# A change to a kernel

A Trainium2 kernel in Tile. Each change is traced through the code before it is run; then its result is given, and at the end why.

## The inputs

From the reference program:

~~~python
D_MODEL = 1024
BATCH = 1
SEQ = 1024
DEPTH = 2
N_MIXERS = 2
N_ATTN_LAYERS = (DEPTH + 1) // 2
N_HGRN_LAYERS = DEPTH // 2
ATTN_HEAD_DIM = 64
ATTN_HEADS = D_MODEL // ATTN_HEAD_DIM
DILATED_PATTERNS = ((128, 1), (512, 4), (2048, 16))
N_GROUPS = len(DILATED_PATTERNS)
ROPE_THETA = 10000.0
HGRN_EXPAND = 128
HGRN_HEADS = D_MODEL // HGRN_EXPAND
HGRN_DK = HGRN_EXPAND
HGRN_DV = D_MODEL // HGRN_HEADS
HGRN_CHUNK = 64
D_FF = 4 * D_MODEL
LN_EPS = 1e-5
RMS_EPS = 1e-6
DEEPNORM_ALPHA = (2 * DEPTH) ** 0.25
DEEPNORM_BETA = (8 * DEPTH) ** -0.25
kernel_name = 'hybrid_dilated_attn_hgrn2_deepnorm'
F32 = jnp.float32
_drawn_inputs = setup_inputs
def setup_inputs(seed: int = 0) -> dict:
    key = jax.random.key(seed)
    ks = jax.random.split(key, 13)
    d_attn_in = N_GROUPS * 3 * ATTN_HEADS * ATTN_HEAD_DIM
    d_attn_out = ATTN_HEADS * ATTN_HEAD_DIM
    d_hgrn_in = 2 * HGRN_HEADS * HGRN_DK + HGRN_HEADS * HGRN_DV
    d_hgrn_out = HGRN_HEADS * HGRN_DV
    nrm = lambda k, shape, scale: jax.random.normal(k, shape, F32) * scale
    return {
        'x': nrm(ks[0], (BATCH, SEQ, D_MODEL), 1.0),
        'attn_w_in': nrm(ks[1], (N_ATTN_LAYERS, D_MODEL, d_attn_in), D_MODEL ** -0.5),
        'attn_w_out': nrm(ks[2], (N_ATTN_LAYERS, d_attn_out, D_MODEL), d_attn_out ** -0.5 * DEEPNORM_BETA),
        'hgrn_w_in': nrm(ks[3], (N_HGRN_LAYERS, D_MODEL, d_hgrn_in), D_MODEL ** -0.5),
        'hgrn_w_out': nrm(ks[4], (N_HGRN_LAYERS, d_hgrn_out, D_MODEL), d_hgrn_out ** -0.5 * DEEPNORM_BETA),
        'hgrn_norm_g': 1.0 + nrm(ks[5], (N_HGRN_LAYERS, d_hgrn_out), 0.02),
        'lb_logits': nrm(ks[6], (DEPTH, HGRN_HEADS * HGRN_DK), 0.1),
        'ln_mix_g': 1.0 + nrm(ks[7], (DEPTH, D_MODEL), 0.02),
        'ln_mix_b': nrm(ks[8], (DEPTH, D_MODEL), 0.02),
        'ln_ffn_g': 1.0 + nrm(ks[9], (DEPTH, D_MODEL), 0.02),
        'ln_ffn_b': nrm(ks[10], (DEPTH, D_MODEL), 0.02),
        'ffn_w_up': nrm(ks[11], (DEPTH, D_MODEL, D_FF), D_MODEL ** -0.5),
        'ffn_w_down': nrm(ks[12], (DEPTH, D_FF, D_MODEL), D_FF ** -0.5 * DEEPNORM_BETA),
    }
def setup_inputs(seed=0):
    import zlib
    import numpy as np
    out = dict(_drawn_inputs(seed))
    spreads = {}
    factors = {'hgrn_norm_g': 60.239, 'lb_logits': 8.0}
    for name, (base, spread) in spreads.items():
        noise = np.random.default_rng([zlib.crc32(name.encode()), seed]).standard_normal(out[name].shape)
        drawn = base * np.exp(spread * noise) if base else spread * noise
        out[name] = __import__('jax').numpy.asarray(drawn.astype(out[name].dtype))
    for name, factor in factors.items():
        out[name] = (out[name] * factor).astype(out[name].dtype)
    return out
~~~

## The kernel

This version passes the check below. Parts that the changes do not touch are left out, as marked.

~~~python
import math
from contextlib import ExitStack
import concourse.bass as bass
import concourse.tile as tile
from concourse import mybir
from concourse.masks import make_identity
from concourse._compat import with_exitstack
F32 = mybir.dt.float32
F32R = mybir.dt.float32r
U8 = mybir.dt.uint8
AF = mybir.ActivationFunctionType
ALU = mybir.AluOpType
AX = mybir.AxisListType
P = 128
D = 1024
S = 1024
NK = D // P
HD = 64
NPAIR = 8
DIL = (1, 4, 8)
GORD = (2, 1, 0)
NG = 3
FF = 4096
NFF = FF // P
ALPHA = 4 ** 0.25
LN_EPS = 1e-5
RMS_EPS = 1e-6
CH = 64
NCH = S // CH
NSLOT = 49
NPRE = 2
PREA = 3
SPILL = (6, 5)
NKA = (6, 7)
EARLY = (2, 0)
NAHEAD = 8
NSTAY = 4
LATE = (2, 2, 2, 1)
LOADUP = 6
SPLITUP = 3
SPLITAH = 5
HOLD = 5
LOADDN = 8
SPLITDN = 2
SPLIT3 = 4
SHIFT = 4
AHEADDN = 4
LOADW = 8
SPLITW = 5
KEEP = (9, 11, 13, 15, 17, 19, 23)
NMIX = 7
VISITS = {(2, 1): ((3, 8), (10, 13), (15, 18)), (0, 2): ((3, 6), (8, 11), (13, 18)),
          (1, 0): ((3, 6), (8, 11), (12, 15), (17, 20))}
VISITS_END = {(2, 1): ((3, 7), (10, 13), (14, 17)), (0, 2): ((5, 8), (9, 12), (13, 18)),
              (1, 0): ((6, 9), (10, 12), (13, 15), (16, 18))}
ROPE = {(2, 1): (((-5, -3, -2, -1), (4, 7, 7, 8)), ((-2, 0, 1, 2), (5, 8, 9, 9))),
        (0, 2): (((-5, -3, -2, -1), (4, 7, 8, 8)), ((-2, 0, 1, 2), (5, 10, 11, 11))),
        (1, 0): (((-5, -3, -2, -1), (4, 8, 8, 8)), ((-2, 0, 1, 2), (5, 10, 11, 11)))}
ROPE_END = {(0, 2): (((-3, -1, 0, 0), (3, 4, 5, 5)), ((-1, 1, 2, 3), (4, 7, 8, 9))),
            (1, 0): (((-4, -2, -2, -1), (3, 5, 6, 6)), ((-1, 3, 4, 4), (4, 7, 8, 9)))}
MIXING = (3, 4, 7, 8, 9, 11, 12)
MIXING_LATE = (4, 5, 11, 12, 13, 14, 15)
MIXING_HELD = (7, 8, 11, 12, 13, 14, 15)
MIXING_END = (3, 4, 5, 6, 7, 8, 9)
MIXED = (14, 17)
# ... lines 66 to 90 left out
):
    nc = tc.nc
    cp = ctx.enter_context(tc.tile_pool(name="cp", bufs=1))
    up = ctx.enter_context(tc.tile_pool(name="up", bufs=NSLOT))
    wp = ctx.enter_context(tc.tile_pool(name="wp", bufs=4))
    sp = ctx.enter_context(tc.tile_pool(name="sp", bufs=4))
    ps = ctx.enter_context(tc.tile_pool(name="ps", bufs=1, space=bass.MemoryType.PSUM))
    dp = ctx.enter_context(tc.tile_pool(name="dp", bufs=1, space=bass.MemoryType.DRAM))
    def U(name, dt=F32):
        return up.tile([P, 1024], dt, name=name, tag="u")
    def bank(tag, name):
        return ps.tile([P, 512], F32, name=name, tag=tag, bufs={"mm": 3, "s": 2, "pt": 2, "o": 1}[tag])
    def small(shape, name, bufs=4, dt=F32):
        return sp.tile(shape, dt, name=name, tag=name, bufs=bufs)
    act = nc.scalar.activation
    class in_order:
        def __init__(self, engines, loose=()):
            self.engines, self.loose = engines, loose
        def __enter__(self):
            self.first = len(nc.cur_bb.bb.instructions)
        def __exit__(self, *_):
            before = {}
            for i in list(nc.cur_bb.bb.instructions)[self.first:]:
                if i.engine in self.engines and i.name not in self.loose:
                    if i.engine in before:
                        tc.add_manual_dep(i, before[i.engine], mybir.DependencyInfo(
                            mybir.DependencyClass.NoSync, mybir.DependencyReason.DATA), reason="in_order")
                    before[i.engine] = i.name
    nc.scalar.preload_act_table_set("natural_log_exp_and_others")
    ident = cp.tile([P, P], F32, name="ident")
    make_identity(nc, ident)
    eps_ln = cp.tile([P, 1], F32, name="eps_ln")
    nc.gpsimd.memset(eps_ln, LN_EPS)
    eps_rms = cp.tile([P, 1], F32, name="eps_rms")
    nc.gpsimd.memset(eps_rms, RMS_EPS)
    one = cp.tile([P, 1], F32, name="one")
    nc.gpsimd.memset(one, 1.0)
    def split(raw, hi, lo):
        act(hi, raw, AF.Copy)
        nc.vector.tensor_sub(lo, raw, hi.bitcast(F32))
    def w_load(ap, name):
        raw = U(name + "r")
        nc.sync.dma_start(raw, ap)
        hi = U(name + "h", F32R)
        lo = U(name + "l", F32R)
        split(raw, hi, lo)
        return hi, lo
    class XT:
        def __init__(self, name):
            self.hi = [U(name + "h", F32R) for _ in range(NK // 2)]
            self.lo = [U(name + "l", F32R) for _ in range(NK // 2)]
        def h(self, k, c=slice(0, 512)):
            return self.hi[k // 2][:, (k % 2) * 512 + c.start:(k % 2) * 512 + c.stop]
        def l(self, k, c=slice(0, 512)):
            return self.lo[k // 2][:, (k % 2) * 512 + c.start:(k % 2) * 512 + c.stop]
    def new_xT(half, name):
        return XT(name)
    def proj(w, xs):
        wh = w[0].rearrange("p (k c) -> p k c", c=P)
        wl = w[1].rearrange("p (k c) -> p k c", c=P)
        o = bank("mm", "pmm")
        for k in range(NK):
            nc.tensor.matmul(o, wh[:, k], xs.h(k), start=k == 0, stop=False)
            nc.tensor.matmul(o, wh[:, k], xs.l(k), start=False, stop=False)
            nc.tensor.matmul(o, wl[:, k], xs.h(k), start=False, stop=k == NK - 1)
        return o
    def rows(ps_t, a, w, t, dm, ks, start, stop):
        n = len(ks)
        for i, k in enumerate(ks):
            ah, al = a[k]
            wh, wl = w[k][:2]
            c = slice(dm * 512, dm * 512 + 512)
            nc.tensor.matmul(ps_t, ah(t), wh[:, c], start=start and i == 0, stop=False)
            nc.tensor.matmul(ps_t, ah(t), wl[:, c], start=False, stop=False)
            nc.tensor.matmul(ps_t, al(t), wh[:, c], start=False, stop=stop and i == n - 1)
    def bcast_rows(ap, name):
        t = U(name)
        nc.sync.dma_start(t, ap.rearrange("(o d) -> o d", o=1).broadcast_to([P, D]))
        return t
    def ln_math(z, gB, bB, store=None):
        st = small([P, 2, 6], "lnst")
# ... lines 172 to 192 left out
    def z_tr(z):
        out_ = []
        for j in range(2):
            pt = bank("pt", "lnpt")
            for i in range(4):
                k = j * 4 + i
                nc.tensor.transpose(pt[:, i * P:(i + 1) * P], z[:, k * P:(k + 1) * P], ident)
            out_.append(pt)
        return out_
    def put(his, los, src, c, eng=None):
        src = src.rearrange("p (k c) -> p k c", c=P)
        for i in range(2):
            hi = his[i].rearrange("p (k c) -> p k c", c=512)[:, :, c]
            lo = los[i].rearrange("p (k c) -> p k c", c=512)[:, :, c]
            act(hi, src[:, 2 * i:2 * i + 2], AF.Copy)
            (eng or nc.vector).tensor_sub(lo, src[:, 2 * i:2 * i + 2], hi.bitcast(F32))
    def ln_tr(t, z, xs):
        x_ = xs[t // 4]
        c = slice((t % 4) * P, (t % 4) * P + P)
        for j, pt in enumerate(z_tr(z)):
            put(x_.hi[2 * j:2 * j + 2], x_.lo[2 * j:2 * j + 2], pt, c)
    class Fast:
        def __init__(self, name):
            self.name, self.parts, self.raw, self.seen = name, {}, {}, []
        def tiles(self, n):
            if n not in self.parts:
                self.parts[n] = ([U(f"{self.name}{n}h", F32R) for _ in range(2)],
                                 [U(f"{self.name}{n}l", F32R) for _ in range(2)])
            return self.parts[n]
        def h(self, n, k):
            return self.parts[n][0][k // 2][:, (k % 2) * 512:(k % 2) * 512 + 512]
        def l(self, n, k):
            return self.parts[n][1][k // 2][:, (k % 2) * 512:(k % 2) * 512 + 512]
        def keep(self, n, t):
            if (n, t % 4 // 2) not in self.raw:
                self.raw[n, t % 4 // 2] = U(f"{self.name}{n}r")
            return self.raw[n, t % 4 // 2][:, (t % 2) * 512:(t % 2) * 512 + 512]
        def add(self, t, z):
# ... lines 231 to 235 left out
            def scratch(n):
                return wp.tile([P, 512], F32, name=f"fs{n}", tag="p" if n % 2 else "pts")
            def put_(n, src, eng=None):
                put(*self.tiles(n), src, c, eng)
            if half == 0:
# ... lines 241 to 268 left out
            put_("T4", t4)
    def parts_of(src, name):
        t = U(name, F32R)
        split(src, t[:, 0:512], t[:, 512:1024])
        return t
    def attention(pre):
# ... lines 275 to 280 left out
        def block(u, t):
            pr, g = units[u]
            return (g * 3 + t) * NPAIR + pr
        pairs = [[(block(u, 1), block(u, 0)) if kind == "qk" else (block(u + 1, 2), block(u, 2))
                  for kind, u in items] for items in groups]
        ORDERS = ((2, 1, 6, 7, 4, 5, 3), (3, 5, 1, 6, 7, 4, 2))
        seq = [(gi, i, j) for gi in range(len(groups)) for i in ORDERS[gi % 2] for j in range(len(groups[gi]))]
        begin_of = [min(n for n, q in enumerate(seq) if q[0] == gi) for gi in range(len(groups))] + [len(seq)]
        L, R = slice(0, 512), slice(512, 1024)
        xtd = dp.tile([7, 2, P, 2048], F32, name="xtd")
        opT, xr, xc = {}, {}, {}
        def load_x(b):
            half, k0 = int(b[1]) - 1, (int(b[0]) - 1) * 2048
            xr[b] = [U("x" + b) for _ in range(2)]
            for q in range(2):
                nc.sync.dma_start(xr[b][q], xT[half, :, k0 + q * 1024:k0 + (q + 1) * 1024])
        def combine_x(name, x, y, eng):
            xc[name] = [U("x" + name) for _ in range(2)]
            for q in range(2):
                eng.tensor_sub(xc[name][q], x[q], y[q])
        def make_T(i):
# ... lines 302 to 313 left out
            for q in range(2):
# ... lines 315 to 317 left out
                else:
                    split(src[q], hi[q], lo[q])
            return hi, lo
        def keep_T(m):
            for n, part in enumerate(opT[m]):
                for q in range(2):
                    nc.sync.dma_start(xtd[ORDERS[0][m] - 1, n][:, q * 1024:(q + 1) * 1024], part[q].bitcast(F32))
        def get_T(m, n):
# ... lines 326 to 328 left out
            if m < 7:
                if m not in opT:
                    opT[m] = make_T(i)
                return
            if m % 7 == 0 or m == 8:
                opT[m] = opT[m - 1 if m % 7 == 0 else 5]
                return
# ... lines 336 to 341 left out
        def load_w(n):
            if n >= len(seq):
                return
            gi, i, j = seq[n]
            for half in {1: (0,), 2: (0,), 6: (0, 1), 7: (0, 1), 3: (0, 1), 5: (1,), 4: (1,)}[i]:
                if (gi, j, half) not in raw:
                    raw[gi, j, half] = U("w" + "ab"[half])
                    nc.sync.dma_start(raw[gi, j, half], w_attn[pairs[gi][j][half]])
        comb = {}
        def split_w_(n):
# ... lines 352 to 354 left out
            v = nc.vector
            a = [raw[gi, j, half][:, c] if (gi, j, half) in raw else None for half in (0, 1) for c in (L, R)]
            back = gi % 2
            if i == 3 and back:
# ... lines 359 to 372 left out
        def sums(gi, j, a):
            v = nc.vector
            if (gi, j) not in comb:
                t = U("wc")
                comb[gi, j] = t[:, L], t[:, R]
                v.tensor_add(t[:, L], a[2], a[3])
                if gi % 2:
                    return
            s1, s2 = comb[gi, j]
            v.tensor_sub(s2, s1, a[0])
        def back_first(n):
            return n < len(seq) and seq[n][1] == 3 and seq[n][0] % 2
        def sums_ahead(n):
            for k in (n, n + 2):
                if back_first(k):
                    gi, _, j = seq[k]
                    sums(gi, j, [raw[gi, j, half][:, c] for half in (0, 1) for c in (L, R)])
        def high_w(n):
            if n not in srcs:
                return
            src = srcs.pop(n)
            t = H[n] = U("H", F32R)
            act(t[:, L], src, AF.Copy)
            loose.add(nc.cur_bb.bb.instructions[-1].name)
            lows[n] = src
        srcs, lows, loose = {}, {}, set()
        def low_w(n):
            if n in lows:
                v = nc.vector
                v.tensor_sub(H[n][:, R], lows.pop(n), H[n][:, L].bitcast(F32))
        mask = cp.tile([P, 384], F32, name="mask")
        sel = cp.tile([P, NG * P], F32R, name="bsel")
        frow = U("frow", F32R)
        mdram = dp.tile([NPAIR, NG, 2, 2, S], F32, name="mdram")
        def constants():
            nc.sync.dma_start(cosT, cos_t)
            nc.sync.dma_start(sinT, sin_t)
            nc.sync.dma_start(mask, masks)
            selw = wp.tile([P, 512], F32, name="selw", tag="p")[:, :NG * P]
            nc.sync.dma_start(selw, bsel)
            act(sel, selw, AF.Copy)
            nc.gpsimd.memset(frow.bitcast(F32), 0.0)
        def nat(ap, g):
            d = DIL[g]
            return ap if d == 1 else ap.rearrange("p (n r) -> p n r", r=d)
        def cls(tl, g):
            d = DIL[g]
            return tl if d == 1 else tl.rearrange("p (r n) -> p n r", r=d)
        class Inner:
            def __init__(self, u, hold):
                self.pr, self.g = units[u]
                self.u, self.hold = u, hold
                self.chunks = [tuple(range(8))] if self.g == 2 else [(0, 1, 2, 3), (4, 5, 6, 7)]
                self.at_, self.p, self.pt, self.s = {}, {}, {}, {}
                self.sS = small([P, 2, 2, 8], "stats", 4)
            def prev(self, b):
                return (self.g == 0 and b > 0) or (self.g == 1 and b % 2 == 1)
            def halves(self, c):
                bl = self.chunks[c]
                return bl[:len(bl) // 2], bl[len(bl) // 2:]
            def banks(self, c):
                bl = self.chunks[c]
                if self.g == 2:
                    return [bl[k:k + 2] for k in range(0, 8, 2)]
                if self.g == 1:
                    return [(bl[0], bl[2]), (bl[1],), (bl[3],)]
                return [(b,) for b in bl]
            def qk(self, c):
                qT, kT = res[self.u, 0], res[self.u, 1]
                for half, bl in enumerate(self.halves(c)):
                    sb = [bank("pt" if half else "s", "s") for _ in range(2)]
                    o = 0
                    for b in bl:
                        n = 256 if self.prev(b) else 128
                        k0 = (b - 1 if self.prev(b) else b) * P
                        for h in range(2):
                            nc.tensor.matmul(sb[h][:, o:o + n], qT[h * HD:(h + 1) * HD, b * P:(b + 1) * P],
                                             kT[h * HD:(h + 1) * HD, k0:k0 + n], start=True, stop=True,
                                             skip_group_check=True)
                        self.s[b] = [t[:, o:o + n] for t in sb]
                        o += n
                for bl in self.banks(c):
                    t = wp.tile([P, 512], F32, name="p", tag="p")
                    for k, b in enumerate(bl):
                        w = 512 if self.prev(b) else 256
                        self.p[b] = t[:, k * 256:k * 256 + w].rearrange("p (h n) -> p h n", h=2)
                    self.at_[bl] = t
            def soft(self, c, step):
                for b in self.chunks[c][2 * step:2 * step + 2]:
                    prev = self.prev(b)
                    m = mask[:, 0:256] if prev else (mask[:, 256:384] if self.g == 2 else mask[:, 128:256])
                    p, sb = self.p.pop(b), self.s.pop(b)
                    for h in range(2):
                        nc.vector.tensor_tensor_reduce(p[:, h], sb[h], m, -0.125, 3.0e38, op0=ALU.add, op1=ALU.min,
                                                       accum_out=self.sS[:, 0, h, b:b + 1])
                    for h in range(2):
                        act(p[:, h], p[:, h], AF.Exp, bias=self.sS[:, 0, h, b:b + 1], scale=-1.0,
                            accum_out=self.sS[:, 1, h, b:b + 1])
            def ptr(self, c, other=False):
                kept = None
                for k, bl in enumerate(self.banks(c)):
                    p = self.at_.pop(bl)
                    w = 512 if len(bl) == 2 or self.prev(bl[0]) else 256
                    pt = bank("pt" if k in ((1, 2) if other else (2, 3)) else "s", "ppt")
                    for o in range(0, w, P):
                        nc.tensor.transpose(pt[:, o:o + P], p[:, o:o + P], ident)
                    if self.hold:
                        if k % 2 == 0:
                            kept = U("ptk")
                        t = kept[:, k % 2 * 512:k % 2 * 512 + 512]
                    else:
                        t = wp.tile([P, 512], F32, name="pts", tag="pts")
                    act(t[:, :w], pt[:, :w], AF.Copy)
                    for i, b in enumerate(bl):
                        self.pt[b] = t[:, i * 256:]
            def vtrans(self, j, where="o"):
                if j == 0:
                    self.vn = U("vn")
                vT = ep[self.u, "v"]
                pt = bank(where, "vpt")
                for i in range(4):
                    b = j * 4 + i
                    nc.tensor.transpose(pt[:, i * P:(i + 1) * P], vT[:, b * P:(b + 1) * P], ident)
                act(self.vn[:, j * 512:(j + 1) * 512], pt, AF.Copy)
                if j:
                    del ep[self.u, "v"]
            def pv(self, c):
                g, d = self.g, DIL[self.g]
                if ogs[self.pr][g] is None:
                    ogs[self.pr][g] = U("og")
                og = ogs[self.pr][g]
                for b in (4, 5, 6, 7, 0, 1, 2, 3) if g == 2 else self.chunks[c]:
                    if b % 4 == 0:
                        o = bank("pt" if g == 2 and b else "o", "o")
                    t = self.pt.pop(b)
                    nb = 2 if self.prev(b) else 1
                    for i in range(nb):
                        kb = b - nb + 1 + i
                        for h in range(2):
                            nc.tensor.matmul(o[h * HD:(h + 1) * HD, (b % 4) * P:(b % 4 + 1) * P],
                                             self.vn[:, kb * P + h * HD:kb * P + (h + 1) * HD],
                                             t[:, (h * nb + i) * P:(h * nb + i + 1) * P],
                                             start=i == 0, stop=i == nb - 1, skip_group_check=True)
                    if b % 4 == 3:
                        hb = b // 4
                        if d == 1:
                            act(og[:, hb * 512:(hb + 1) * 512], o, AF.Copy)
                        else:
                            r = d // 2
                            act(og.rearrange("p (n r) -> p r n", r=d)[:, hb * r:(hb + 1) * r, :],
                                o.rearrange("p (r n) -> p r n", r=r), AF.Copy)
            def stats(self):
                pt = bank("o", "mpt")
                nc.tensor.transpose(pt[:32, 0:P], self.sS.rearrange("p w a b -> p (w a b)"), ident)
                self.sr = small([32, P], "sr", 2)
                act(self.sr, pt[:32, 0:P], AF.Copy)
            def stats_out(self):
                nc.gpsimd.dma_start(mdram[self.pr, self.g].rearrange("w h (b q) -> (w h b) q", q=P), self.sr)
        def stats_in(pr, g):
            ml_, md, d = ml[pr], mdram[pr, g], DIL[g]
            if d == 1:
                nc.gpsimd.dma_start(ml_[:, :, 0, :], md.rearrange("w h (i n) -> (h i) w n", n=P))
                return
            for w in range(2):
                for h in range(2):
                    nc.gpsimd.dma_start(
                        ml_[8 * h:8 * h + 8, w, g, :].rearrange("i (r n) -> i r n", r=d),
                        md[w, h].rearrange("(r i n) -> i r n", r=d, i=8))
        def combine(pr, ml, frow):
            def cv(tl, g):
                d = DIL[g]
                return tl if d == 1 else tl.rearrange("p (r n) -> p n r", r=d)
            m = ml[:, 0]
            l = ml[:, 1]
            v = nc.vector
            mn = small([16, P], "mn", 1)
            v.tensor_tensor(nat(mn, 1), nat(m[:, 0], 1), cv(m[:, 1], 1), op=ALU.min)
            v.tensor_tensor(nat(mn, 2), nat(mn, 2), cv(m[:, 2], 2), op=ALU.min)
            for g in range(NG):
                v.tensor_sub(cv(m[:, g], g), nat(mn, g), cv(m[:, g], g))
            yield
            act(m, m, AF.Exp)
            yield
            v.tensor_mul(l, l, m)
# ... lines 557 to 565 left out
            yield
            act(fh, l, AF.Copy)
            yield
            v.tensor_sub(fl, l, fh.bitcast(F32))
            for i, f in enumerate((fh, fl)):
                yield
                for g in range(NG):
                    r = 4 * g + 2 * i
                    nc.gpsimd.dma_start(frow[r:r + 2, :].bitcast(F32).rearrange("h (i t) -> h i t", t=P),
                                      f[:, g, :].bitcast(F32))
        def combine_mul(pr, og, hb, frow):
            c = slice(hb * 512, hb * 512 + 512)
            acc = og[0]
            for g in GORD:
                fb = bank("s", "fb")
                nc.tensor.matmul(fb, sel[:, g * P:(g + 1) * P], frow[:, c], start=True, stop=True)
                nc.vector.tensor_mul(og[g][:, c], og[g][:, c], fb)
                if g != GORD[-1]:
                    yield
            nc.vector.tensor_add(og[2][:, c], og[2][:, c], og[1][:, c])
            nc.vector.tensor_add(acc[:, c], acc[:, c], og[2][:, c])
            yield
            if hb:
                if pr < SPILL[0]:
                    nc.gpsimd.dma_start(ond[0, pr], acc)
                    oN.append(ond[0, pr])
                else:
# ... lines 593 to 596 left out
        def at(slot, f, first=False):
            fill.setdefault(slot, []).insert(0 if first else len(fill.get(slot, [])), f)
        ep, acc, part = {}, {}, {}
        ml, ogs = {}, {}
        def half_of(tile, h, d):
            if d == 1:
                return tile[:, h * 512:h * 512 + 512]
            n = 512 // d
            return tile.rearrange("p (r n) -> p n r", r=d)[:, h * n:(h + 1) * n, :]
        def product(n):
# ... lines 607 to 609 left out
            if begin:
                acc[j] = bank("mm", "pmm")
            o, w = acc[j], H.pop(n)
            hi, lo = opT[m_of(n)]
            for k in range(4):
                wh, wl = w[:, k * P:(k + 1) * P], w[:, 512 + k * P:512 + (k + 1) * P]
                c = slice(k % 2 * 512, k % 2 * 512 + 512)
                nc.tensor.matmul(o, wh, hi[k // 2][:, c], start=begin and k == 0, stop=False, skip_group_check=True)
                nc.tensor.matmul(o, wh, lo[k // 2][:, c], start=False, stop=False, skip_group_check=True)
                nc.tensor.matmul(o, wl, hi[k // 2][:, c], start=False, stop=end and k == 3, skip_group_check=True)
            v = nc.vector
            kind, u = groups[gi][j]
# ... lines 622 to 677 left out
        def m_of(n):
            return seq[n][0] * 7 + ORDERS[seq[n][0] % 2].index(seq[n][1])
        rots = {}
        def rope(u, t, step):
            e, v = ep[u, "qk"[t]], nc.vector
            if step == 0:
# ... lines 684 to 700 left out
        def visit_a(u, c):
            while pend:
                pend.pop(0)()
            inner[u].qk(c)
        def visit_b(u, c, halves):
            w = inner[u]
            for k, (q, h) in enumerate(halves):
                unit(q).vtrans(h, "s" if k else "o")
            w.ptr(c, len(halves) > 1)
            if c == len(w.chunks) - 1:
                w.stats()
            if not w.hold:
                pend.append(lambda: w.pv(c))
        def unit(u):
            pr = units[u][0]
            if pr not in ml:
                ml[pr] = small([16, 2, NG, P], "ml", 1)
                ogs[pr] = [None] * NG
            if u not in inner:
                inner[u] = Inner(u, u >= len(units) - 4)
            return inner[u]
        def begin_mix(pr):
            if pr == NPAIR - 1:
                frows[pr] = U("frow", F32R)
                nc.gpsimd.memset(frows[pr].bitcast(F32), 0.0)
            steps = combine(pr, ml[pr], frows.get(pr, frow))
            muls[pr] = [lambda: next(steps, None)] * NMIX
            for hb in range(2):
                m_ = combine_mul(pr, ogs[pr], hb, frows.get(pr, frow))
                muls[pr] += [lambda m_=m_: next(m_, None)] * 3
                tails[pr, hb] = lambda m_=m_: next(m_, None)
# ... lines 732 to 846 left out
        def __init__(self, w_dram, name, mixer):
            self.w_dram, self.name, self.mixer = w_dram, name, mixer
            self.w, self.raw, self.xo = {}, {}, [None, None]
        def load_w(self, k):
            raw = U("wor")
            self.w[k] = (U("woh", F32R), U("wol", F32R), raw)
            self.split_w(k, 0)
# ... lines 854 to 859 left out
            def steps():
                for k in range(PREA):
                    raw = self.w[k][2]
                    hi, lo = U("woh", F32R), U("wol", F32R)
                    self.w[k] = hi, lo, raw
                    split(raw[:, :512], hi[:, :512], lo[:, :512])
                    yield
                    self.split_k(k, 0)
                    yield
            return steps()
        def split_w(self, k, dm):
            hi, lo, raw = self.w[k]
            c = slice(dm * 512, dm * 512 + 512)
            nc.sync.dma_start(raw[:, c], self.w_dram[k][:, c])
            split(raw[:, c], hi[:, c], lo[:, c])
            if dm == 1:
                self.w[k] = (hi, lo)
        def load(self, k, oN, h):
            if k >= SPILL[self.mixer]:
                self.raw[k] = oN[k]
                return
            self.raw[k] = U("onr")
            c = slice(h * 512, h * 512 + 512)
            nc.sync.dma_start(self.raw[k][:, c], oN[k][:, c])
        def split_k(self, k, h):
            if self.xo[h] is None:
                self.xo[h] = new_xT(h, self.name + "o")
            split(self.raw[k][:, h * 512:(h + 1) * 512], self.xo[h].h(k), self.xo[h].l(k))
        def pre(self, oN):
            for k in range(NPRE):
                self.load(k, oN, 0)
                self.load_w(k)
            for k in range(NPRE):
                self.split_k(k, 0)
# ... lines 894 to 910 left out
        def load_z(t):
            while len(z) <= min(t, 7):
                zt = U("z")
                nc.sync.dma_start(zt, resid(len(z)))
                z.append(zt)
# ... lines 916 to 920 left out
        def tick():
            count[0] += 1
            while fill and count[1] * ticks < count[0] * total:
                for f in fill.pop(0):
                    f()
                count[1] += 1
        def stage_a(tiles, ks):
            os = [bank("mm", "pmm") for _ in tiles]
            for k in ks:
                for (t, dm), o in zip(tiles, os):
                    rows(o, a, w, t, dm, (k,), k == ks[0], k == ks[-1])
                    tick()
            for (t, dm), o in zip(tiles, os):
                c = slice(dm * 512, dm * 512 + 512)
                nc.vector.scalar_tensor_tensor(z[t][:, c], z[t][:, c], ALPHA, o, op0=ALU.mult, op1=ALU.add)
                parts[t, dm] = ks
        ahead = [k for k in range(NK)]
        def second(n):
            for _ in range(n):
                if ahead and len(oN) > ahead[0]:
                    k = ahead.pop(0)
                    pr.load(k, oN, 1)
                    split_k(k, 1)
# ... lines 944 to 973 left out
        def tr(t):
            xn.add(t, z[t])
# ... lines 976 to 1008 left out
    def ffn(li, xf, late, res, gB_ap, bB_ap, last, pre=None):
        hd = hds[li]
        SRC = ("A11", "A12", "S4", "A22", "S1", "S2", "S3")
        NB = ("11", "21", "22", "T4", "T1", "T2", "T3")
        NP = NFF // 2
        v = nc.vector
        L, R = slice(0, 512), slice(512, 1024)
# ... lines 1016 to 1019 left out
        st = [{} for _ in range(NP)]
        def key(p, half, i):
            return p, half, p < NAHEAD and i < 3
        def load_up(n):
# ... lines 1024 to 1035 left out
        def split_up(n):
# ... lines 1037 to 1046 left out
            if i in (6, 7):
                c1 = wp.tile([P, 512], F32, name="wc1", tag="p")
                c2 = wp.tile([P, 512], F32, name="wc2", tag="pts")
# ... lines 1050 to 1057 left out
            high_up(p, i, a22 if i == 4 else comb[p][i])
        def high_up(p, i, src):
            t = H[p, i] = U("H", F32R)
            act(t[:, L], src, AF.Copy)
            lows.append((t, src))
        lows = []
        def low_up():
            while lows:
                t, src = lows.pop(0)
                v.tensor_sub(t[:, R], src, t[:, L].bitcast(F32))
        def pair_tile(p, name):
            if name not in st[p]:
                st[p][name] = U("up" + name)
            return st[p][name][:, L], st[p][name][:, R]
        def acc(p, i):
            n = "A" if i < 3 else "B" if i in (6, 7) else "D" if i == 4 else "C"
            if n not in st[p]:
                even = ("mm", "mm", "mm")
                odd = ("s", "s", "o")
                tags = odd if p % 2 else even
                st[p][n] = bank("mm" if p < NAHEAD and n == "A" else tags["ABCD".index(n) % 3], "pup")
            return st[p][n]
        def store(p, n, ap):
            nc.sync.dma_start(hd[SRC.index(n), p], ap)
        def square(p, n, c):
            act(c, c, AF.Relu)
            act(c, c, AF.Square)
            if n:
                store(p, n, c)
# ... lines 1087 to 1129 left out
        sums = []
        def sum_up(n):
            for f, o_, a_, b_, p, name in [sums.pop(0) for _ in range(min(n, len(sums)))]:
                f(o_, a_, b_)
                store(p, name, o_)
        ORD = (1, 6, 7, 5, 4, 2)
        PASS = ((0, 1), (2,), (3,))
# ... lines 1137 to 1139 left out
        def held(n, j):
            if (n, j // 2) not in hold:
                hold[n, j // 2] = U("hold")
            return hold[n, j // 2][:, (j % 2) * 512:(j % 2) * 512 + 512]
# ... lines 1144 to 1175 left out
        def split_down(n):
            if n >= len(steps):
                return
            if n in ops:
                return
            first = len(nc.cur_bb.bb.instructions)
            split_step(n)
            if n - HOLD in begun:
                for i in list(nc.cur_bb.bb.instructions)[first:]:
                    tc.add_manual_dep(i, begun[n - HOLD], mybir.DependencyInfo(
                        mybir.DependencyClass.NoSync, mybir.DependencyReason.DATA), reason="hold")
        def split_step(n):
            i, j, qs = steps[n]
            t, r = rows_.pop(n)
            if i == 3:
                S_ = wp.tile([P, 512], F32R, name="d3s", tag="pts")
# ... lines 1192 to 1199 left out
            S_ = parts_of(t, "dS")
# ... lines 1201 to 1233 left out
        z, sb, norm, todo = {}, {}, {}, []
        def piece(n, q):
            if (n, q // 2) not in sb:
                sb[n, q // 2] = U("sb" + n)
            return sb[n, q // 2][:, (q % 2) * 512:(q % 2) * 512 + 512]
        def residual(q0):
            for t in range(q0, q0 + 4):
                z[t] = U("z")
                nc.sync.dma_start(z[t], res[t * P:(t + 1) * P, :])
        def mix(t, c, other):
            v.scalar_tensor_tensor(z[t][:, c], z[t][:, c], ALPHA, other, op0=ALU.mult, op1=ALU.add)
        def plus(t, c, o):
            v.tensor_add(z[t][:, c], o, z[t][:, c])
        xn = [None, None]
        def tr(t):
            if xn[t // 4] is None:
                xn[t // 4] = new_xT(t // 4, f"f{li}n")
            ln_tr(t, z[t], xn)
        def norm_of(t):
            if last:
                ln_math(z[t], norm["g"], norm["b"], out[t * P:(t + 1) * P, :])
                return
            ln_math(z[t], norm["g"], norm["b"])
            nc.sync.dma_start(x3d[t * P:(t + 1) * P, :], z[t])
        def finish(t):
            norm_of(t)
            if not last:
                tr(t)
# ... lines 1262 to 1365 left out
    def hgrn_consts():
        lg = cp.tile([P, 2, 8], F32, name="lg")
        nc.sync.dma_start(lg, lb_logits)
        cc = {}
        def c8(name):
            cc[name] = cp.tile([P, 8], F32, name="hc_" + name)
            return cc[name]
# ... lines 1373 to 1375 left out
        e = cp.tile([P, 2, 8], F32, name="hc_e")
# ... lines 1377 to 1388 left out
        v.tensor_scalar(oml, lb, -1.0, 1.0, op0=ALU.mult, op1=ALU.add)
        def safe_ln(src, name):
            t = c8(name)
            v.tensor_scalar(t, src, 1e-18, None, op0=ALU.max)
            act(t, t, AF.Ln)
            return t
        def cut(t, src, name):
            m = c8(name)
            v.tensor_scalar(m, src, 0.0, None, op0=ALU.is_gt)
            v.tensor_mul(t, t, m)
            v.tensor_scalar(m, m, -1.0, 1e30, op0=ALU.add, op1=ALU.mult)
            v.tensor_add(t, t, m)
        A = safe_ln(lb, "A")
        cut(A, lb, "Am")
        C = safe_ln(oml, "C")
# ... lines 1404 to 1414 left out
        CA = c8("CA")
        v.tensor_sub(CA, C, A)
        g = cp.tile([P, 8], F32, name="hg")
        nc.sync.dma_start(g, hgrn_g)
        cm = cp.tile([P, 512], U8, name="cm")
        cmf = wp.tile([P, 512], F32, name="cmf", tag="p")
# ... lines 1421 to 1424 left out
        def __init__(self):
            self.order = [(hd, t) for hd in range(8) for t in (1, 0, 2)]
            self.loaded = {}
        def prefetch(self, i):
            if i < len(self.order) and i not in self.loaded:
                hd, t = self.order[i]
                self.loaded[i] = w_load(w_hgrn[t * 8 + hd], "w")
    def hgrn(xs, late, consts, pre, gw):
# ... lines 1433 to 1439 left out
        def head_pieces(hd, kd, kd2, qd, vT, dec, oNt):
            st = {}
            def trans(src, name):
                d = U(name)
                for j in range(2):
                    pt = bank("pt", "hpt")
                    for i in range(4):
                        b = j * 4 + i
                        nc.tensor.transpose(pt[:, i * P:(i + 1) * P], src[:, b * P:(b + 1) * P], ident)
                    act(d[:, j * 512:(j + 1) * 512], pt, AF.Copy)
                st[name] = d
            def amat(j):
                s = bank("s", "as")
                for i in range(4):
                    t = j * 4 + i
                    nc.tensor.matmul(s[:, i * P:(i + 1) * P], kd[:, t * P:(t + 1) * P], qd[:, t * P:(t + 1) * P],
                                     start=True, stop=True, skip_group_check=True)
                nc.vector.copy_predicated(aTs[j], cm, s)
# ... lines 1458 to 1475 left out
            def state(c):
                return st["S"][c // 8][:, (c % 8) * P:(c % 8 + 1) * P]
            def omats():
                os = [bank("o", "ho"), bank("s", "ho")]
                for t in range(8):
                    cs = slice(t % 4 * P, (t % 4 + 1) * P)
                    nc.tensor.matmul(os[t // 4][:, cs], aTs[t // 4][:, cs], st["vn"][:, t * P:(t + 1) * P],
                                     start=t % 4 == 0, stop=False, skip_group_check=True)
                for c in range(1, NCH):
                    cs = slice(c // 2 % 4 * P, (c // 2 % 4 + 1) * P)
                    nc.tensor.matmul(os[c // 8][(c % 2) * CH:(c % 2) * CH + CH, cs], qd[:, c * CH:(c + 1) * CH],
                                     state(c), start=False, stop=c % 8 > 5, skip_group_check=True)
                for j in range(2):
                    onorm(j, os[j])
            def onorm(j, o):
                sq = wp.tile([P, 512], F32, name="sq", tag="p")
# ... lines 1492 to 1501 left out
                on = wp.tile([P, 512], F32, name="on", tag="pts")
# ... lines 1503 to 1505 left out
            def otr(j):
                on = st.pop(("on", j))
                pt = bank("pt", "opt")
                for i in range(4):
                    nc.tensor.transpose(pt[:, i * P:(i + 1) * P], on[:, i * P:(i + 1) * P], ident)
                act(oNt[:, j * 512:(j + 1) * 512], pt, AF.Identity, scale=gT[:, hd:hd + 1])
                if hd < SPILL[1] and j == 1:
                    nc.sync.dma_start(ond[1, hd], oNt)
# ... lines 1514 to 1525 left out
        for hd in range(8):
# ... lines 1527 to 1534 left out
            for t, h in slots:
# ... lines 1536 to 1542 left out
                o = proj(loaded[bi], xs[h])
                act(e[t][:, h * 512:(h + 1) * 512], o, AF.Copy)
                both = (t, 1 - h) in seen
                seen.add((t, h))
                if pend:
                    for f in pend.pop(0):
                        f()
                if late:
                    late.pop(0)()
                if both and t == 1:
                    z = e[1]
                    a1 = U("a1")
                    act(a1, z, AF.Abs)
                    act(a1, a1, AF.Exp, scale=-1.0)
                    act(a1, a1, AF.Ln, bias=one)
                    ls = U("ls")
                    nc.vector.scalar_tensor_tensor(ls, z, 0.0, a1, op0=ALU.min, op1=ALU.subtract)
                    nc.vector.scalar_tensor_tensor(z, z, 0.0, a1, op0=ALU.max, op1=ALU.add)
                    act(a1, ls, AF.Abs, bias=CA[:, hd:hd + 1])
                    act(a1, a1, AF.Exp, scale=-1.0)
                    act(a1, a1, AF.Ln, bias=one)
                    nc.vector.tensor_scalar(ls, ls, C[:, hd:hd + 1], A[:, hd:hd + 1], op0=ALU.add, op1=ALU.max)
                    nc.vector.tensor_add(ls, ls, a1)
                    nc.vector.tensor_tensor_scan(a1, sm, ls, 0.0, op0=ALU.mult, op1=ALU.add)
                    b = a1
                    bl = b.rearrange("p (c i) -> p c i", i=CH)[:, :, CH - 1:CH]
                    nc.vector.tensor_add(z, z, b)
                    act(ls, z, AF.Exp, bias=C[:, hd:hd + 1], scale=-1.0)
                    zv = z.rearrange("p (c i) -> p c i", i=CH)
                    nc.vector.tensor_tensor(zv, bl.broadcast_to([P, NCH, CH]), zv, op=ALU.subtract)
                    act(z, z, AF.Exp, bias=C[:, hd:hd + 1])
                    dec = small([P, NCH], "dec", 2)
                    act(dec, bl.rearrange("p c i -> p (c i)"), AF.Exp)
                    cur.update(kd=ls, kd2=z, dec=dec, b=b)
                if both and t == 0:
                    q = e[0]
                    a3 = U("a3")
                    act(a3, q, AF.Abs)
                    act(a3, a3, AF.Exp, scale=-1.0)
                    act(a3, a3, AF.Ln, bias=one)
                    nc.vector.scalar_tensor_tensor(a3, q, 0.0, a3, op0=ALU.min, op1=ALU.subtract)
                    nc.vector.tensor_add(a3, a3, cur["b"])
                    act(a3, a3, AF.Exp)
                    nc.vector.tensor_mul(q, q, a3)
                    cur["qd"] = q
# ... lines 1588 to 1594 left out
    ond = dp.tile([2, NK, P, S], F32, name="ond")
    hds = [dp.tile([7, NFF // 2, P, 512], F32, name=f"hd{i}") for i in range(2)]
    p1d = dp.tile([2, NAHEAD, P, 512], F32, name="p1d")
    x1d = dp.tile([S, D], F32, name="x1d")
    x3d = dp.tile([S, D], F32, name="x3d")
    x5d = dp.tile([S, D], F32, name="x5d")
# ... lines 1601 to 1609 left out
    xf, late = outproj_ln(pr, oN, fill, lambda t: x3d[t * P:(t + 1) * P, :],
                          ln_mix_g[1], ln_mix_b[1], x5d)
    ffn(1, xf, late, x5d, ln_ffn_g[1], ln_ffn_b[1], True)
def _constants():
    import numpy as np
    f = np.float32
    half = HD // 2
    inv = (f(10000.0) ** (-np.arange(half, dtype=f) * f(2.0 / HD))).astype(f)
    ang = inv[:, None] * np.arange(S, dtype=f)[None, :]
    c, s = np.cos(ang).astype(f), np.sin(ang).astype(f)
    cos_t = np.concatenate([c, c, c, c], 0)
    sin_t = np.concatenate([-s, s, -s, s], 0)
    qi = np.arange(P)[:, None]
    kj = np.arange(P)[None, :]
    neg = f(-1.0e30)
    prev = np.where(kj >= qi, f(0), neg)
    own = np.where(kj <= qi, f(0), neg)
    pk = np.where((kj <= qi) & (kj % 2 == qi % 2), f(0), neg)
    masks = np.concatenate([prev, own, pk], 1).astype(f)
    cm = ((kj >= qi) & (kj // CH == qi // CH)).astype(f)
    cmask = np.tile(cm, (1, 4))
    sm = np.ones((P, S), f)
    sm[:, ::CH] = 0.0
    rows = np.arange(P)[:, None]
    bsel = np.concatenate([((rows // 4 == g) & (rows % 2 == np.arange(P)[None, :] // HD)).astype(f)
                           for g in range(NG)], 1)
    return {"cos_t": cos_t, "sin_t": sin_t, "masks": masks, "cmask": cmask, "smask": sm, "bsel": bsel}
def _arrays(inputs):
    import numpy as np
    i = {k: np.asarray(v) for k, v in inputs.items()}
    def cols(w):
        n = w.shape[-1] // P
        return w.reshape(NK, P, n, P).transpose(2, 1, 0, 3).reshape(n, P, NK * P)
    x = i["x"][0]
    xt = x.T.reshape(NK, P, 2, 512).transpose(2, 1, 0, 3).reshape(2, P, NK * 512)
    arr = {
# ... lines 1646 to 1656 left out
        "ln_ffn_b": i["ln_ffn_b"],
        "w_up": np.stack([cols(i["ffn_w_up"][l]) for l in range(2)]),
        "w_down": i["ffn_w_down"].reshape(2, NFF, P, D),
    }
    arr.update(_constants())
    return {k: np.ascontiguousarray(v) for k, v in arr.items()}
def kernel(**inputs):
    import numpy as np
    import concourse.bacc as _bacc
    import concourse.tile as _tile
# ... lines 1667 to 1670 left out
    args = [nc.dram_tensor(k, v.shape, _mybir.dt.from_np(v.dtype), kind="ExternalInput").ap()
            for k, v in arrays.items()]
    o = nc.dram_tensor("out_0_dram", (S, D), F32, kind="ExternalOutput").ap()
# ... lines 1674 to 1678 left out
~~~

## The check

Each version is built for the chip and then run in the instruction-level simulator with its race detector on. The run must end, and the outputs must be finite and agree with the reference within bounds. A version can fail by a data race, a semaphore race, a deadlock, NaN or inf, wrong values, a read of memory that it has not written, or a refusal by the build. The simulator fills memory that was never written with NaN and refuses most reads of bytes that still belong to an earlier tile. Tile gives a tile its slot at its first write; tiles of one tag take their slots in the order in which the code first writes them, while other ready work may be reordered; a deadlock over slots is found when the kernel is built. The race detector takes semaphore waits and drains, with what follows from them, as order. Queue order serves between TensorE's matmuls and transposes, except in the row-tile case below; on another engine it does not order a compute instruction's write after an earlier compute instruction's read, whatever the distance. It also counts as data races, when nothing orders them, two engines on one PSUM bank and 32-partition quadrant, reads included; two matmuls from different row tiles of one tiling mode into one bank and quadrant; and two Pool instructions in which different Q7 cores both read or both write the same 16 partitions, the cores being counted from each operand's start partition. A wait on an engine's compute instruction covers its earlier compute instructions. Most reads of SBUF or PSUM bytes last written under another tensor's name are refused, padding included.

## Change 1, to the kernel above

~~~diff
--- before.py
+++ after.py
@@ -17,7 +17,7 @@
 NK = D // P
 HD = 64
 NPAIR = 8
-DIL = (1, 4, 8)
+DIL = (1, 4, 16)
 GORD = (2, 1, 0)
 NG = 3
 FF = 4096
@@ -26,6 +26,7 @@
 LN_EPS = 1e-5
 RMS_EPS = 1e-6
 CH = 64
+CL = 64
 NCH = S // CH
 NSLOT = 49
 NPRE = 2
@@ -400,7 +401,7 @@
             if n in lows:
                 v = nc.vector
                 v.tensor_sub(H[n][:, R], lows.pop(n), H[n][:, L].bitcast(F32))
-        mask = cp.tile([P, 384], F32, name="mask")
+        mask = cp.tile([P, 320], F32, name="mask")
         sel = cp.tile([P, NG * P], F32R, name="bsel")
         frow = U("frow", F32R)
         mdram = dp.tile([NPAIR, NG, 2, 2, S], F32, name="mdram")
@@ -433,12 +434,25 @@
             def banks(self, c):
                 bl = self.chunks[c]
                 if self.g == 2:
-                    return [bl[k:k + 2] for k in range(0, 8, 2)]
+                    return [bl[:4], bl[4:]]
                 if self.g == 1:
                     return [(bl[0], bl[2]), (bl[1],), (bl[3],)]
                 return [(b,) for b in bl]
             def qk(self, c):
                 qT, kT = res[self.u, 0], res[self.u, 1]
+                if self.g == 2:
+                    for half, bl in enumerate(self.halves(c)):
+                        sb = bank("pt" if half else "s", "s")
+                        t = wp.tile([P, 512], F32, name="p", tag="p")
+                        for k in range(8):
+                            o, cl = slice(k * CL, k * CL + CL), slice((half * 8 + k) * CL, (half * 8 + k + 1) * CL)
+                            for h in range(2):
+                                r = slice(h * HD, (h + 1) * HD)
+                                nc.tensor.matmul(sb[r, o], qT[r, cl], kT[r, cl], start=True, stop=True,
+                                                 skip_group_check=True)
+                            self.s[half * 8 + k], self.p[half * 8 + k] = sb[:, o], t[:, o]
+                        self.at_[bl] = t
+                    return
                 for half, bl in enumerate(self.halves(c)):
                     sb = [bank("pt" if half else "s", "s") for _ in range(2)]
                     o = 0
@@ -458,9 +472,19 @@
                         self.p[b] = t[:, k * 256:k * 256 + w].rearrange("p (h n) -> p h n", h=2)
                     self.at_[bl] = t
             def soft(self, c, step):
+                if self.g == 2:
+                    st = self.sS.rearrange("p w a b -> p w (a b)")
+                    cs = range(4 * step, 4 * step + 4)
+                    for k in cs:
+                        nc.vector.tensor_tensor_reduce(self.p[k], self.s.pop(k), mask[:, 256:256 + CL], -0.125, 3.0e38,
+                                                       op0=ALU.add, op1=ALU.min, accum_out=st[:, 0, k:k + 1])
+                    for k in cs:
+                        p = self.p.pop(k)
+                        act(p, p, AF.Exp, bias=st[:, 0, k:k + 1], scale=-1.0, accum_out=st[:, 1, k:k + 1])
+                    return
                 for b in self.chunks[c][2 * step:2 * step + 2]:
                     prev = self.prev(b)
-                    m = mask[:, 0:256] if prev else (mask[:, 256:384] if self.g == 2 else mask[:, 128:256])
+                    m = mask[:, 0:256] if prev else mask[:, 128:256]
                     p, sb = self.p.pop(b), self.s.pop(b)
                     for h in range(2):
                         nc.vector.tensor_tensor_reduce(p[:, h], sb[h], m, -0.125, 3.0e38, op0=ALU.add, op1=ALU.min,
@@ -472,8 +496,8 @@
                 kept = None
                 for k, bl in enumerate(self.banks(c)):
                     p = self.at_.pop(bl)
-                    w = 512 if len(bl) == 2 or self.prev(bl[0]) else 256
-                    pt = bank("pt" if k in ((1, 2) if other else (2, 3)) else "s", "ppt")
+                    w = 512 if len(bl) > 1 or self.prev(bl[0]) else 256
+                    pt = bank("pt" if k in ((1, 2) if other else (1,) if self.g == 2 else (2, 3)) else "s", "ppt")
                     for o in range(0, w, P):
                         nc.tensor.transpose(pt[:, o:o + P], p[:, o:o + P], ident)
                     if self.hold:
@@ -484,7 +508,7 @@
                         t = wp.tile([P, 512], F32, name="pts", tag="pts")
                     act(t[:, :w], pt[:, :w], AF.Copy)
                     for i, b in enumerate(bl):
-                        self.pt[b] = t[:, i * 256:]
+                        self.pt[b] = t[:, i * (P if self.g == 2 else 256):]
             def vtrans(self, j, where="o"):
                 if j == 0:
                     self.vn = U("vn")
@@ -506,7 +530,16 @@
                         o = bank("pt" if g == 2 and b else "o", "o")
                     t = self.pt.pop(b)
                     nb = 2 if self.prev(b) else 1
-                    for i in range(nb):
+                    if g == 2:
+                        for k in range(2):
+                            r = slice(k * CL, (k + 1) * CL)
+                            for h in range(2):
+                                q = (b % 4) * P + k * CL
+                                nc.tensor.matmul(o[h * HD:(h + 1) * HD, q:q + CL],
+                                                 self.vn[r, b * P + h * HD:b * P + (h + 1) * HD],
+                                                 t[r, h * CL:(h + 1) * CL], start=True, stop=True,
+                                                 skip_group_check=True)
+                    for i in range(0 if g == 2 else nb):
                         kb = b - nb + 1 + i
                         for h in range(2):
                             nc.tensor.matmul(o[h * HD:(h + 1) * HD, (b % 4) * P:(b % 4 + 1) * P],
@@ -535,6 +568,11 @@
                 return
             for w in range(2):
                 for h in range(2):
+                    if g == 2:
+                        src = md.rearrange("w h s -> (w h s)").rearrange("(w c h q) -> w c h q", w=2, h=2, q=CL)
+                        nc.gpsimd.dma_start(ml_[8 * h:8 * h + 8, w, g, :].rearrange("i (r n) -> i r n", r=d),
+                                            src[w, :, h].rearrange("c (i n) -> i c n", i=8))
+                        continue
                     nc.gpsimd.dma_start(
                         ml_[8 * h:8 * h + 8, w, g, :].rearrange("i (r n) -> i r n", r=d),
                         md[w, h].rearrange("(r i n) -> i r n", r=d, i=8))
@@ -1624,7 +1662,7 @@
     neg = f(-1.0e30)
     prev = np.where(kj >= qi, f(0), neg)
     own = np.where(kj <= qi, f(0), neg)
-    pk = np.where((kj <= qi) & (kj % 2 == qi % 2), f(0), neg)
+    pk = np.where(kj[:, :CL] <= qi % CL, f(0), neg)
     masks = np.concatenate([prev, own, pk], 1).astype(f)
     cm = ((kj >= qi) & (kj // CH == qi // CH)).astype(f)
     cmask = np.tile(cm, (1, 4))
~~~

### Trace

**Step 1. The hunks in order.**
- `DIL` for group 2 goes from 8 to 16: `nat`, `cls`, `cv`, `half_of` and the `og` copy now use 16 classes of 64 tokens.
- `CL = 64` is new.
- `mask` shrinks from 384 to 320 columns.
- `banks` for g = 2 gives two groups of four blocks.
- `qk` for g = 2: one PSUM bank `sb` per half ("s", then "pt"), one "p" tile per half, 16 matmuls per bank.
- `soft` for g = 2: four reduces and four Exp per step on [128, 64] slices, statistics in `st[:, w, k]`.
- `ptr`: the width test becomes `len(bl) > 1`, the bank tag for k = 1 changes, and `self.pt[b]` steps by 128.
- `pv` for g = 2: four matmuls per block into `o`, operands sliced by `r`.
- `stats_in` for g = 2: a new DRAM source pattern from `mdram`.
- `pk` becomes [128, 64].

**Step 2. Mask shape.** `kj[:, :CL]` is [1, 64] and `qi % CL` is [128, 1], so `pk` is [128, 64]. The concatenation is 128 + 128 + 64 = 320 columns, equal to the tile. `mask[:, 256:320]` allows key j ≤ query p mod 64, which is causal inside one class for both heads. A window of 2048 covers all 1024 tokens, so no lower bound is needed.

**Step 3. The `qk` matmuls by hand.**
- half 0, k 0, h 0: `sb[0:64, 0:64]` from `qT[0:64, 0:64]`, `kT[0:64, 0:64]`. Operands start at partition 0, output at partition 0: tile (row 0, column 0).
- h 1: `sb[64:128, 0:64]` from `qT[64:128, 0:64]`: tile (row 64, column 64).
- half 1, k 7: `cl` = 960:1024, `o` = 448:512, inside both tensors.

Do two row tiles meet in one bank and quadrant? Row tile 0 writes only quadrants 0 and 1, and row tile 64 writes only quadrants 2 and 3. The check counts a race per bank and quadrant, and these quadrants are disjoint, so the detector's condition is not met here. Every matmul has `start=True, stop=True`. It clears bits and not data, and nothing accumulates. All 512 columns on 128 partitions get written.

**Step 4. `soft`.** Steps 0 to 3 give k = 0..3 up to 12..15, all keys that `qk` set. The old code used `chunks[c][2*step:2*step+2]` over eight blocks, which also needs four steps. The caller is left out. `st` is [128, 2, 16], and columns 0..15 are written for both w. Each reduce has one PSUM input (`sb[:, o]`) and one SBUF input (`mask`), both starting at partition 0. VectorE alone reads `sb`. The Exp reads `p` and the bias column that the reduce wrote, under the same tile names, and Tile orders those with semaphores.

**Step 5. `ptr`.** `bl` = (0,1,2,3) and (4,5,6,7) equal the `halves` tuples used as keys in `self.at_`. `w` = 512 gives four transposes. Columns o:o+128 of `p` hold two classes, so after the transpose partitions 0:64 are the keys of class 2b, partitions 64:128 are the keys of class 2b+1, and the columns are (h, query). k = 0 takes "s", and k = 1 takes "pt" in both branches of `other`. For g = 1, `len(bl) > 1` matches the old `== 2`. With `hold`, one `ptk` tile carries both halves. Fewer "p" and "pts" tiles are live than before: two instead of four.

**Step 6. The `pv` matmuls by hand.** The order is b = 4, 5, 6, 7, 0, 1, 2, 3. At b = 4, `o = bank("pt", "o")` is taken, and it serves b = 4..7.
- k 0, h 0: output `o[0:64, 0:64]`, `vn[0:64, 512:576]`, `t[0:64, 0:64]`: tile (row 0, column 0).
- k 0, h 1: output `o[64:128, 0:64]`, `vn[0:64, 576:640]`, `t[0:64, 64:128]`: tile (row 0, column 64).
- k 1, h 0: output `o[0:64, 64:128]`, `vn[64:128, 512:576]`, `t[64:128, 0:64]`: tile (row 64, column 0).
- k 1, h 1: output `o[64:128, 64:128]`: tile (row 64, column 64).
- Last block, b = 3: `q` = 384 and 448, bank "o", same pattern.

The arithmetic is right: `vn` rows 64:128 of block b are the tokens of class 2b+1. The access pattern is the question. The first and third matmuls come from row tiles 0 and 64 of the same 64×64 mode, and both write quadrants 0 and 1 of one bank. The second and fourth do the same on quadrants 2 and 3. The old loop used all 128 partitions of `vn` and `t`, which is a single row tile.

**Step 7. Does anything order them?** The columns differ (0:64 against 64:128), so there is no data dependency between them. The Trainium skill's page "PSUM — Partial Sum Buffer" states that different row tiles cannot access one bank at the same time, that software must synchronise them, and that such pairs raised the collision error. Its page "TensorE: Matmul & The Clock Gate" states that matmuls on distinct row groups run concurrently, a few nanoseconds apart. Tile gives two TensorE instructions queue order only, and the check excludes queue order across row tiles. The four matmuls are adjacent on TensorE. All read the same `t`, written by one `act(t[:, :w], pt[:, :w], AF.Copy)`, and the same `vn` half, so any wait falls before the first. No printed line puts a wait on TensorE's own completion, or a drain, between k = 0 and k = 1. The only printed manual edges, in `in_order` and `split_down`, are NoSync. The pair is unordered on every schedule.

**Step 8. The `og` copy.** d = 16 gives r = 8. The destination `og` "p r n" `[:, hb*8:hb*8+8, :]` is [128, 8, 64], and the source `o` viewed with r = 8 is [128, 8, 64]. Token n·16 + class receives column class·64 + n, and the two halves fill the whole tile.

**Step 9. Statistics.** The transpose gives `sr` row w·16 + c and column h·64 + q. `stats_out` writes flat offset row·128 + column, which is (w c h q) with sizes 2, 16, 2, 64 = 4096 elements. `src[w, :, h]` is [16, 64], regrouped to [8, 16, 8]. The destination is [8 partitions, r = 16, n = 8]. Partition i holds tokens i·128 + n·16 + r, so class r has q = 8i + n, which matches. All 4096 elements are written by `stats_out` under `mdram`. In `combine`, `nat` and `cv` both give [16, 8, 16].

**Step 10. Left out.** `rope`, the tail of `product` and part of `combine` are not printed. `half_of` gives n = 32 and divides evenly.

**Step 11. Weighing.** Shapes, indices, mask and statistics close, and pool use shrinks. The `qk` row tiles land in disjoint quadrants. The one fault that follows from printed lines is in `pv`: row tiles 0 and 64 write the same bank and quadrants with nothing between them. `GORD` lists group 2 first, but the lines that order the units are left out; the fault recurs for every group-2 block wherever it runs. The forecast is a data race on bank `o`, first at b = 4 of the first group-2 unit.

Verdict before the run: it fails with a data race (chance of passing: 6 in 100).

### Result

The version failed with a data race.

~~~text
PsumBankConflict: PSUM bank conflict (core 0): PE WRITE(o_1002) and the earlier PE WRITE(o_1002) both use PSUM bank 5, partitions 0-31, and nothing orders them: the earlier instruction is PE instruction #434 and engine PE is only synchronized with PE instructions through #408. PSUM collision: two Tensor Engine matmuls from different row tiles (stationary operands at SBUF partitions 0 and 64, tiling mode 64x64) write the same PSUM bank quadrant (partitions 0-63 and 0-63) without ordering. The PE array runs different row tiles of one tiling mode concurrently; on trn2 this is NRT error 1004 (PSUM_COLLISION) at 4 or more fp32 columns per matmul and silently wrong sums at 1-2 columns.
Prior Instruction I-1003 :  PE Matmult wait:S[Activation_49]>=93 out=[dt.float32@o_1002_set:[[512, 64], [1, 64]]] in=[dt.float32@pts_948_set:[[512, 64], [1, 64]], dt.float32@vn_923_set+512:[[1024, 64], [1, 64]]] start_tensor_calc=True stop_tensor_calc=True tile_size=(64, 64) tile_position=(0, 0) 
Current Instruction I-1005 :  PE Matmult out=[dt.float32@o_1002_set+64:[[512, 64], [1, 64]]] in=[dt.float32@pts_948_set+32768:[[512, 64], [1, 64]], dt.float32@vn_923_set+66048:[[1024, 64], [1, 64]]] start_tensor_calc=True stop_tensor_calc=True tile_size=(64, 64) tile_position=(64, 0) 
~~~

## Trying a fix

Steps 6 and 7 found this: o_1002 is the first `o`, the columns +0 and +64 are k = 0 and k = 1 at b = 4, and positions (0, 0) and (64, 0) are their row tiles. Each row tile needs its own bank; `qk` already has disjoint quadrants.

~~~diff
--- before.py
+++ after.py
@@ -526,7 +526,8 @@
                     ogs[self.pr][g] = U("og")
                 og = ogs[self.pr][g]
+                os = [bank(tag, "o") for tag in ("pt", "o")] if g == 2 else []
                 for b in (4, 5, 6, 7, 0, 1, 2, 3) if g == 2 else self.chunks[c]:
-                    if b % 4 == 0:
-                        o = bank("pt" if g == 2 and b else "o", "o")
+                    if g != 2 and b % 4 == 0:
+                        o = bank("o", "o")
                     t = self.pt.pop(b)
                     nb = 2 if self.prev(b) else 1
@@ -535,6 +536,6 @@
                             r = slice(k * CL, (k + 1) * CL)
                             for h in range(2):
-                                q = (b % 4) * P + k * CL
-                                nc.tensor.matmul(o[h * HD:(h + 1) * HD, q:q + CL],
+                                q = b * CL
+                                nc.tensor.matmul(os[k][h * HD:(h + 1) * HD, q:q + CL],
                                                  self.vn[r, b * P + h * HD:b * P + (h + 1) * HD],
                                                  t[r, h * CL:(h + 1) * CL], start=True, stop=True,
@@ -547,5 +548,5 @@
                                              t[:, (h * nb + i) * P:(h * nb + i + 1) * P],
                                              start=i == 0, stop=i == nb - 1, skip_group_check=True)
-                    if b % 4 == 3:
+                    if g != 2 and b % 4 == 3:
                         hb = b // 4
                         if d == 1:
@@ -555,4 +556,7 @@
                             act(og.rearrange("p (n r) -> p r n", r=d)[:, hb * r:(hb + 1) * r, :],
                                 o.rearrange("p (r n) -> p r n", r=r), AF.Copy)
+                for k, o in enumerate(os):
+                    act(og.rearrange("p (n r k) -> p k r n", r=d // 2, k=2)[:, k],
+                        o.rearrange("p (r n) -> p r n", r=d // 2), AF.Copy)
             def stats(self):
                 pt = bank("o", "mpt")
~~~

Row tile 0 now writes only the "pt" bank and row tile 64 only the "o" bank. Eight blocks of 64 columns fill each bank's 512 columns, and the two copies scatter classes 2b and 2b+1 over all of `og`. The bank count stays two, but both are held for the whole of `pv`; allocation still follows code order. The main remaining risk is a fault in left-out lines or later statistics that the early stop hid. Chance of passing: 80 in 100.

The patched version passed the check.

The run confirms that one bank per row tile removes the conflict, and that the interleaved `og` copies and the regrouped statistics give values within bounds; the patched version was not run on a chip. The patch cures the fault and keeps the change's 64-token classes. A bank for each row tile is one cure and not the only one: by the check's rule, a semaphore wait between the two row tiles' matmuls would order them too. It gives up the split of group 2 by `hb`: both banks stay taken until all eight blocks are multiplied, and neither half is copied earlier.

## Why change 1 failed

The deciding rule comes from the message and the check: two row tiles of one tiling mode may not write one PSUM bank and quadrant unordered, and queue order between TensorE instructions does not count across row tiles. Before the change, `pv` fed all 128 partitions of `vn` and `t`, a single row tile.

The Trainium skill's page "PSUM — Partial Sum Buffer" reports error 1004 at four or more fp32 columns; these matmuls write 64, so a chip would likely be harmed too (not run).

The trace in hindsight. Steps 6 and 7 decided it: the first listed the tiles that share quadrants, and the second showed that nothing orders them. The patched version keeps `qk`, so the check accepts its disjoint quadrants from step 3; the chip is not run. Step 4 rested on the left-out caller of `soft`, and step 10 on left-out `rope`, `product` and `combine` lines. The patched version settles both doubts for the simulator, and step 11's open unit order no longer matters. The trace named no second fault, and the run showed none.

To carry over. When a change slices matmul operands at different start partitions, such as 0 and 64, list each matmul's row tile with its PSUM bank and quadrants. Where two row tiles of one mode write the same bank and quadrant with nothing between them, disjoint columns do not help: put them in separate banks or separate quadrants, or order them with a semaphore wait.
